# A change to a kernel

A Trainium2 kernel in raw Bass. Each change is traced through the code before it is run; then its result is given, and at the end why.

## The inputs

From the reference program:

~~~python
D_MODEL = 1024
BATCH = 1
SEQ = 256
DEPTH = 2
CTX_LEN = 256
GRID_W = 64
MLA_HEADS = 8
QK_NOPE_DIM = 64
QK_ROPE_DIM = 32
QK_HEAD_DIM = QK_NOPE_DIM + QK_ROPE_DIM
V_HEAD_DIM = 64
Q_LORA_RANK = 256
KV_LORA_RANK = 128
MLA_OUT = MLA_HEADS * V_HEAD_DIM
CONV_DIM = 512
CONV_K = 3
IN_SPLITS = [Q_LORA_RANK,
             Q_LORA_RANK + KV_LORA_RANK,
             Q_LORA_RANK + KV_LORA_RANK + QK_ROPE_DIM,
             Q_LORA_RANK + KV_LORA_RANK + QK_ROPE_DIM + CONV_DIM,
             Q_LORA_RANK + KV_LORA_RANK + QK_ROPE_DIM + 2 * CONV_DIM]
D_IN = Q_LORA_RANK + KV_LORA_RANK + QK_ROPE_DIM + 3 * CONV_DIM
KV_COL_START = Q_LORA_RANK
KV_COL_END = Q_LORA_RANK + KV_LORA_RANK + QK_ROPE_DIM
MIX_WIDTH = MLA_OUT + CONV_DIM
D_FF = 2816
N_MOD = 9
ROPE_BASE = 10000.0
EPS = 1e-6
Q_BLOCK = 128
ATTN_SCALE = 1.0 / math.sqrt(QK_HEAD_DIM)
HEAD_DIM = 64
ROPE_THETA = 10000.0
NEG_INF = -1e30
NA_HEADS = 8
NA_WIN_H = 8
NA_WIN_W = 16
DIFF_HEADS = 4
SWA_BLOCK = 128
def setup_inputs(seed=0):
    out = dict(first_inputs(seed))
    for name, value in second_inputs(seed + 1).items():
        if name != "x":
            out[name + "_2"] = value
    return out
def setup_inputs(seed=0):
    import zlib
    import numpy as np
    out = dict(_drawn_inputs(seed))
    spreads = {}
    factors = {'ctx': 3.274,
     'b_ada': 2.979,
     'q_norm_w': 8.0,
     'kv_norm_w': 8.0,
     'norm1_g_2': 5.319,
     'norm2_g_2': 4.097,
     'na_rpb_2': 8.0,
     'diff_lambda_2': 4.436,
     'diff_subln_g_2': 4.998,
     'swa_sink_2': 8.0}
    for name, (base, spread) in spreads.items():
        noise = np.random.default_rng([zlib.crc32(name.encode()), seed]).standard_normal(out[name].shape)
        drawn = base * np.exp(spread * noise) if base else spread * noise
        out[name] = __import__('jax').numpy.asarray(drawn.astype(out[name].dtype))
    for name, factor in factors.items():
        out[name] = (out[name] * factor).astype(out[name].dtype)
    return out
~~~

## The kernel

This version passes the check below. Parts that the changes do not touch are left out, as marked.

~~~python
from contextlib import ExitStack
from functools import lru_cache
import concourse.bass as bass
import numpy as np
from concourse import mybir
F32 = mybir.dt.float32
F32R = mybir.dt.float32r
U32 = mybir.dt.uint32
BF16 = mybir.dt.bfloat16
ALU = mybir.AluOpType
ACT = mybir.ActivationFunctionType
AX = mybir.AxisListType.X
P = 128
D = 1024
KC = D // P
TL, TC = 256, 256
T = TL + TC
LAT, CTX = slice(0, TL), slice(TL, T)
# ... lines 19 to 23 left out
QK, NOPE, ROPE, VD = 96, 64, 32, 64
# ... lines 25 to 36 left out
GRID = 64
NA_H, NA_W = 8, 16
HD = 64
# ... lines 40 to 42 left out
PH, NKEYS, TOPK = 8, 128, 16
# ... lines 44 to 53 left out
SUB = 8
BLOCK = 16
GROUP = 8
UP_BANKS = (0, 1, 6)
KEY_BANK, TURN_BANK = 2, 7
OUT_BANKS = 6
X_BANKS = ((0, 1), (6, 7))
WORK = 22016
# ... lines 62 to 80 left out
ORDER = {0: (3, 2, 0, 1), 1: (0, 1)}
PICKED = 3
DENSE = {0: 3 * P, 1: TL}
# ... lines 84 to 88 left out
def routing_units(l):
    tile, between, blocks = (16, 2, DENSE[0] // BLOCK) if l == 0 else (28, 4, DENSE[1] // BLOCK)
    first = tile * len(ORDER[l])
    tiles = [range(j * tile, j * tile + tile) for j in range(len(ORDER[l]))]
    gates = [range(first + b * between, first + b * between + between) for b in range(blocks)]
    return tiles, gates, range(first + blocks * between, NKEYS)
# ... lines 95 to 97 left out
def routing_panels(l):
    tiles, gates, rest = routing_units(l)
# ... lines 100 to 115 left out
def picked_places():
    tiles, gates, rest = routing_units(0)
# ... lines 118 to 121 left out
def picked_unit(place):
    kind, k, c = place
    tiles, gates, rest = routing_units(0)
# ... lines 125 to 145 left out
    before = [k for k in range(q) if row_buffer(k) == row_buffer(q)]
# ... lines 147 to 149 left out
    before = row_before(q)[0]
# ... lines 151 to 156 left out
def split_beside(l):
    tiles, gates, rest = routing_units(l)
    return [units[-1] for units in gates] if l == 1 else list(rest[1:-2:2])
# ... lines 160 to 167 left out
    before = 0 if l == 0 else NKEYS - len(split_beside(0))
# ... lines 169 to 176 left out
class Plan:
    def __init__(self):
# ... lines 179 to 203 left out
        for l, name in ((0, "even"), (1, "odd")):
# ... lines 205 to 215 left out
            for j in range(len(tiles)):
                self.key_unit[l, j] = self.use(name, f"peer_keys_{l}", 0, UNIT, 16 + keys[j] + 3)
                first = 0 if j == 0 else tiles[j - 1][keys_at(l, j - 1)] // 2
# ... lines 219 to 248 left out
class Steps:
    def __init__(self, eng, sem):
        self.eng, self.sem, self.n = eng, sem, 0
# ... lines 252 to 256 left out
    def link(self, ins):
        self.count(ins)
        self.wait()
def first_places():
    at, out = 0, []
    for first, last, width in PAIR_BLOCKS:
# ... lines 263 to 265 left out
def wait_for(eng, sem, value):
    if value > 0:
        eng.wait_ge(sem, value)
def spread(ap, axis, n):
    ap = ap.unsqueeze(axis)
    return ap.to_broadcast([n if i == axis else s for i, s in enumerate(ap.shape)])
def build(nc, d, out_dram, stop=None):
    plan = Plan()
    lay, n_params = param_layout()
    with ExitStack() as ctx:
        sb = lambda name, shape: ctx.enter_context(nc.sbuf_tensor(name, shape, F32))
        sem = lambda name: ctx.enter_context(nc.semaphore(name))
# ... lines 278 to 280 left out
        def high_low(name, shape, at, floats=0):
            return nc.alloc_sbuf_tensor_at(name, shape, F32R, offset=at + 4 * floats)
# ... lines 283 to 285 left out
        work, work_at = placed("work", [P, WORK])
        ring_low = high_low("weight_ring_low", [P, SLOTS, UNIT], ring_at)
        h_low = high_low("h_low", [P, KC, T], h_at)
# ... lines 289 to 300 left out
        ps = [ctx.enter_context(nc.psum_tensor(f"bank{b}", [P, 512], F32)) for b in range(BANKS)]
        gates_dram = nc.dram_tensor("gates", [T // BLOCK, P, NKEYS * BLOCK], F32, kind="Internal").ap()
# ... lines 303 to 362 left out
        lora_ready, conv_input, conv_ready = sem("lora_ready"), sem("conv_input"), sem("conv_ready")
        scores_done, max_ready, exp_done = sem("scores_done"), sem("max_ready"), sem("exp_done")
        probs_turned, turned_copied = sem("probs_turned"), sem("turned_copied")
        probs_joined = sem("probs_joined")
        outs_done, rows_ready = sem("outs_done"), sem("rows_ready")
        inverses_ready, pairs_scaled = sem("inverses_ready"), sem("pairs_scaled")
        inverses_turned, inverses_copied = sem("inverses_turned"), sem("inverses_copied")
# ... lines 370 to 376 stand in the diff
        gelu_ready = sem("gelu_ready")
        gelu_stored = [sem(f"gelu_stored{b}") for b in range(2)]
        gelu_loaded = [sem(f"gelu_loaded{b}") for b in range(4)]
        gate_spread, gate_copied, x_turned, final_loaded = sem("gate_spread"), sem("gate_copied"), sem("x_turned"), sem("final_loaded")
        final_added, final_weighted, final_squared, final_bias = (sem(f"final_{n}") for n in ("added", "weighted", "squared", "bias"))
        final_rooted, final_inverted, first_scaled, second_scaled = (sem(n) for n in ("final_rooted", "final_inverted", "first_scaled", "second_scaled"))
# ... lines 383 to 515 left out
        cand, cand2 = (work[:, pick_at2 + k * PH * SUMS:pick_at2 + (k + 1) * PH * SUMS].rearrange("p (h n) -> p h n", h=PH) for k in range(2))
        same = nc.alloc_sbuf_tensor_at("same", [P, PH, TOPK, TOPK], BF16, offset=work_at + 4 * pick_at2)
        keyed = nc.alloc_sbuf_tensor_at("keyed", [P, PH, TOPK, TOPK], BF16, offset=work_at + 4 * pick_at2 + 2 * PH * TOPK * TOPK)
        places = nc.alloc_sbuf_tensor_at("places", [P, 2, PH, TOPK], BF16, offset=work_at + 4 * (pick_at2 + HP * NKEYS))
# ... lines 520 to 525 left out
        routed = take(3, T)
        peer_high_at = 15744
        gelu_at = peer_high_at + KC * T
        gelu_parts = {l: work[:, gelu_at:gelu_at + 4 * t].rearrange("p (a b t) -> p a b t", a=2, b=2) for l, t in ((0, DENSE[0]), (1, T))}
        assert gelu_at + 4 * T <= WORK
        peer_h_high = high_low("peer_h_high", [P, KC, T], work_at, peer_high_at)
        query_w_high = high_low("query_w_high", [P, 2, UNIT], work_at, down_at)
# ... lines 533 to 541 stand in the diff
        gelu_far = h[:, 0:4, :].rearrange("p (a b) t -> p a b t", a=2)
        gates_size = DENSE[0] * GROUP
        gate_part = lambda at: work[:, at:at + gates_size].rearrange("p (b f k) -> p b f k", b=DENSE[0] // BLOCK, f=GROUP)
        gate_first = gate_part(0), gate_part(HP * T)
        near_at = gates_size
        gelu_nears[0] = work[:, near_at:near_at + 4 * DENSE[0]].rearrange("p (a b t) -> p a b t", a=2, b=2)
        first_low_at = near_at + 4 * DENSE[0]
        row0 = HP * T - HP * P - D
        assert first_low_at + DENSE[0] <= row0
        down_ats = {0: HP * T + gates_size, 1: down_at}
        down_highs = {l: high_low(f"down_high_{l}", [P, 2, 2, D], work_at, down_ats[l]) for l in range(2)}
        assert down_at + 4 * D <= peer_high_at
        hidden_high = high_low("hidden_high", [P, 2, 2, T], work_at, peer_high_at)
        hidden_low = high_low("hidden_low", [P, 2, 2, T], work_at, peer_high_at + 4 * T)
        first_hidden = high_low("first_hidden", [P, 4, TL], work_at, down_at + 4 * D)
        first_high = high_low("first_high", [P, DENSE[0]], work_at, down_ats[0] + 4 * D)
        first_low = high_low("first_low", [P, DENSE[0]], work_at, first_low_at)
        assert down_at + 4 * D + 4 * TL <= peer_high_at and down_ats[0] + 4 * D + DENSE[0] <= peer_high_at
# ... lines 560 to 606 left out
        def weight_unit(name, s, k):
            if name[:3] == "ffn":
                return plan.in_unit[name][k]
            first = dict(mix="in_{}", even="even_in", odd="odd_in", peer="peer_q_{}")[name.split("_")[0]]
# ... lines 611 to 742 left out
        def _(sp):
            first = lay["ident"][0]
            sp.dma_start(params[:, first:], d["params"][:, first:]).then_inc(params_loaded, 16)
            sp.dma_start(x[:, :, LAT], d["x"]).then_inc(x_loaded, 16)
# ... lines 747 to 756 left out
            def peer_loads(name, l, t):
                nt, b0, t0, p0 = t // P, at[name]["peer"], at[name]["ptile"], plan.panel0[name]
                t = DENSE[l]
                e0, blocks, stored0 = b0 * NKEYS, t // BLOCK, b0 * DENSE[0] // BLOCK
                gates, up = routing_units(l)[1], routing_panels(l)[2]
# ... lines 762 to 765 left out
                def store_gates(b):
                    sp.wait_ge(gates_copied, 4 * (stored0 + b + 1))
                    sp.dma_start(gates_dram[b], gate_tile[:, b % 2].rearrange("p f k -> p (f k)")).then_inc(gates_stored[b % 2], 16)
                def load_gelu(m):
                    sp.wait_ge(gelu_stored[m % 2], 16 * (b0 * PAIRS // 2 + m // 2 + 1))
                    dst = gelu_nears[l] if m % 4 < 2 else gelu_far
                    sp.dma_start(dst[:, m % 2, :, 0:t], gelu_dram[m, :, :, 0:t]).then_inc(gelu_loaded[m % 4], 16)
                def load_gates(g, half):
                    part = slice(half * blocks // 2, (half + 1) * blocks // 2)
                    src = gates_dram[part, :, g * GROUP * BLOCK:(g + 1) * GROUP * BLOCK].rearrange("b s k -> s b k")
                    sp.dma_start(gates_in(l, g)[:, part].rearrange("p b f k -> p b (f k)"), src).then_inc(gates_loaded[g % 2], 16)
# ... lines 777 to 781 left out
                for u in range(plan.up_unit[l, 0] + SLOTS, down0 + SLOTS):
# ... lines 783 to 787 left out
                    if u - SLOTS in pair_of:
# ... lines 789 to 795 left out
                        for half in range(2):
                            if kept == blocks and j == gates_kept + half + (1 if l == 1 else 2):
                                for b in range(2):
                                    sp.wait_ge(gates_stored[b], 16 * (stored0 + (blocks if l == 0 or half else blocks // 2)) // 2)
# ... lines 800 to 824 left out
            while u < len(plan.loads) and plan.loads[u][0] in names:
                name = plan.loads[u][0]
                if u == plan.in_unit["ffn1_0"][2]:
                    sp.dma_start(params[:, 0:first], d["params"][:, 0:first]).then_inc(tables_loaded, 16)
# ... lines 829 to 855 left out
        def _(pe):
            mm = nc.tensor.matmul
# ... lines 858 to 865 left out
            def first_products(name, s, blocks):
                r0, n0 = at[name]["rounds"], at[name]["normed"] - KC
                high, w_high = high_of(name)
# ... lines 869 to 1012 left out
            def out_product(name, t):
                b0, order, high = at[name]["parts"], parts_order(name), parts_high[name]
                p0, j0 = at[name]["pooled"], at[name]["pooled_proj"]
                def proj_ready(dc):
                    if dc < pooled_proj(name):
                        pe.wait_ge(proj_pooled, j0 + dc + 1)
                    else:
                        pe.wait_ge(proj_split, b0 - j0 + dc - pooled_proj(name) + 1)
                late = len(parts_of(name)[0][max(parts_of(name)[0])])
                def product(dc, places):
                    slot = proj_unit(name, dc) % SLOTS
                    for k in places:
# ... lines 1025 to 1027 left out
                        elif dc == 0 or k >= KC - late:
                            pe.wait_ge(parts_split, b0 - p0 + k - len(pooled_parts(name)) + 1)
# ... lines 1030 to 1045 left out
            def attention(name, beside_first_scores=lambda: None):
                jobs, dsts, subs = job_lists[name]
                n, m0, ns = 2 * len(jobs), at[name]["tile"], len(subs)
                def scores(i):
# ... lines 1050 to 1052 left out
                    mm(ps[m % 4][:, 0:j["nk"]], j["q"][q], j["k"], start=True, stop=True).then_inc(scores_done, 1)
# ... lines 1054 to 1132 left out
            def h_projections(name, s, specs, p=0):
                f0, r0 = at[name]["free"], at[name]["rounds"]
                high = high_of(name)[0]
# ... lines 1136 to 1150 left out
            def value_rows(name, s, k0, width, p, tiles, half=None, bank0=None):
                f0, r0, per = at[name]["free"], at[name]["rounds"], UNIT // width
                bank0 = p if bank0 is None else bank0
                high = high_of(name)[0]
# ... lines 1155 to 1221 left out
            def peer_stage(name, s):
# ... lines 1223 to 1226 left out
                t, b0 = DENSE[l], at[name]["peer"]
                blocks, e0, g0 = t // BLOCK, b0 * NKEYS, b0 * DENSE[0] // BLOCK
                tiles, gates, rest = routing_units(l)
                down_high = down_highs[l]
                def key_scores(j):
# ... lines 1232 to 1237 left out
                    for b in range(4):
                        for k in range(4):
                            hp = 4 * b + k
                            i = mm(ps[KEY_BANK + b][:, k * P:k * P + P], pq[:, tt, hp, :], block_of(u, hp), start=True, stop=True)
                        i.then_inc(panel_done, 1)
                def turn_h():
                    pe.wait_ge(keys_scored, 4 * (t0 + 1))
                    for k, part in enumerate((peer_h_high, h_low)):
                        for kc in range(KC):
                            i = nc.tensor.transpose(ps[KEY_BANK + 2 * k + kc // 4][:, kc % 4 * P:kc % 4 * P + P],
                                                    part[:, kc, picked_tokens].bitcast(F32), ident)
                    i.then_inc(h_turned, 1)
                def turn_picks(j, dense):
                    pe.wait_ge(picks_ready, t0 + j + 1)
                    wait_for(pe, routed_copied, r0 + dense)
                    for k in range(3):
                        i = nc.tensor.transpose(ps[TURN_BANK][:, k * P:k * P + P], picks[:, k].rearrange("p a b -> p (a b)"), ident)
                    i.then_inc(panel_done, 1)
# ... lines 1256 to 1261 stand in the diff
                        for k in range(4):
                            i = mm(ps[bank][:, k * P:k * P + P], second_mark[:, q % 2, 4 * c + k], first_mark[:, q % 2, 4 * c + k],
                                   start=True, stop=True)
                        i.then_inc(gates_done, 1)
                def up(n):
                    slot = plan.up_unit[l, n // 2] % SLOTS
                    if n in split_beside(l):
                        pe.wait_ge(up_split_dve, splits_before(l) + split_beside(l).index(n) + 1)
                    else:
                        pe.wait_ge(up_split, pool_splits(l, gates, n))
                    if n >= 3:
                        pe.wait_ge(gelu_ready, e0 + n - 2)
                    for kc in range(KC):
                        w = slice(n % 2 * D + kc * P, n % 2 * D + kc * P + P)
                        o = split_product(ps[UP_BANKS[n % 3]][:, 0:t], up_high[:, n % 3, kc * P:kc * P + P], ring_low[:, slot, w],
                                          peer_h_high[:, kc, 0:t], h_low[:, kc, 0:t], kc == 0, kc == KC - 1)
# ... lines 1278 to 1297 left out
                def rows_product(n, half, tiles=range(2)):
                    m, k, slot, high, low = down_parts(n)
# ... lines 1300 to 1304 left out
                def chunk_product(n, dc):
                    m, k, slot, high, low = down_parts(n)
# ... lines 1307 to 1358 left out
                pe.wait_ge(gates_copied, 4 * (g0 + blocks))
# ... lines 1360 to 1375 left out
        def _(act):
            A = nc.scalar.activation
            def round_unit(name, s, k):
# ... lines 1379 to 1384 left out
                A(unit_high(name, k), ring[:, u % SLOTS, :], ACT.Copy).then_inc(in_rounded, 1)
# ... lines 1386 to 1407 left out
            def norm_stage(name, s):
# ... lines 1409 to 1415 left out
                if "next" in s:
# ... lines 1417 to 1419 left out
                    high = high_of(s["next"][0])[0]
                    for kc in range(KC):
# ... lines 1422 to 1428 left out
                        A(high[:, kc, 0:t], h[:, kc, 0:t], ACT.Copy).then_inc(h_rounded, 1)
                    round_unit(*s["next"], 2)
            def ffn_stage(name, s):
                t, f0, p0 = s["t"], at[name]["ffn"] * FC, plan.panel0[name]
                o0, q0 = at[name]["ffn"] * KC, p0 + 2 * FC
                def round_out(v):
# ... lines 1435 to 1441 left out
                    A(out_part(v), ring[:, u % SLOTS, 0:FH * P], ACT.Copy).then_inc(out_rounded, 1)
                def round_chunk(f):
# ... lines 1444 to 1449 left out
                    A(ffn_high(f)[:, 0:t], ffn_hidden[:, f, 0:t], ACT.Copy).then_inc(ffn_rounded, 1)
# ... lines 1451 to 1484 left out
            def round_part(name, kc):
                w = T if name in ("mix_0", "even") else TL
                A(parts_high[name][:, kc, 0:w], h[:, kc, 0:w], ACT.Copy).then_inc(parts_rounded, 1)
            def round_proj(name, dc):
# ... lines 1489 to 1492 left out
                A(proj_weights(name, dc), ring[:, u % SLOTS, dc % 2 * D:dc % 2 * D + D], ACT.Copy).then_inc(proj_rounded, 1)
# ... lines 1494 to 1502 left out
            def attention(name):
# ... lines 1504 to 1527 left out
                def copy_inverses(p):
# ... lines 1529 to 1531 left out
                    A(rows_of(name)[:, p % 2].rearrange("p a b -> p (a b)"), ps[6 + p % 2][:, TL:2 * TL], ACT.Copy).then_inc(inverses_copied, 1)
                def copy_sub(q):
                    r = turns_before_sub(name, q)
                    act.wait_ge(probs_turned, r + 1)
                    A(subs[q], ps[4 + r % 2][:, 0:2 * P], ACT.Copy, scale=sub_gain).then_inc(turned_copied, 1)
# ... lines 1537 to 1578 left out
            def root(name, k, dst, panel, bank, cols, width):
                act.wait_ge(panel_done, plan.panel0[name] + panel + 1)
                A(dst, ps[bank][:, 0:cols], ACT.Sqrt, bias=eps[:, 0:1], scale=1.0 / width).then_inc(root_ready, 1)
            def mix_stage(name, s):
# ... lines 1583 to 1605 left out
                for tt in range(4):
                    act.wait_ge(panel_done, plan.panel0[name] + 28 + tt + 1)
                    A(mla_v[:, tt, :], ps[(28 + tt) % BANKS][:, :], ACT.Copy).then_inc(values_copied, 1)
# ... lines 1609 to 1615 left out
            def final_norm():
# ... lines 1617 to 1624 left out
                def scale_rows(tt):
# ... lines 1626 to 1628 left out
                    A(rows, rows, ACT.Copy, scale=row_scale[:, tt:tt + 1]).then_inc(first_scaled, 1)
# ... lines 1630 to 1636 left out
            def peer_stage(name, s):
                l, t, t0, p0 = s["l"], s["t"], at[name]["ptile"], plan.panel0[name]
                t, b0 = DENSE[l], at[name]["peer"]
                blocks, e0, g0 = t // BLOCK, b0 * NKEYS, b0 * DENSE[0] // BLOCK
                keys, picked, up, behind = routing_panels(l)
                tiles, gates, rest = routing_units(l)
                gelu_out, gate_tile, down_high = gelu_parts[l], gate_tiles[l], down_highs[l]
                def round_up(n):
# ... lines 1645 to 1648 left out
                    A(up_high[:, n % 3, :], ring[:, u % SLOTS, n % 2 * D:n % 2 * D + D], ACT.Copy).then_inc(up_rounded, 1)
                def gelu(n):
                    act.wait_ge(panel_done, p0 + 16 + up[n] + 1)
                    wait_for(act, gelu_stored[n // 2 % 2], 16 * (b0 * PAIRS // 2 + n // 4))
# ... lines 1653 to 1655 left out
                def copy_keys(tt):
                    for b in range(4):
                        act.wait_ge(panel_done, p0 + 16 + keys[tt] + b + 1)
                        A(sc[:, 4 * b:4 * b + 4, :].rearrange("p a b -> p (a b)"), ps[KEY_BANK + b][:, :], ACT.Copy).then_inc(keys_scored, 1)
                def copy_gates(q):
                    b = q // 2
                    if q % 2 == 0:
                        wait_for(act, gates_stored[b % 2], 16 * (g0 // 2 + b // 2))
                    for c in range(2 * (q % 2), 2 * (q % 2) + 2):
# ... lines 1665 to 1670 stand in the diff
                    round_up(n)
                def weigh_marks(q):
                    act.wait_ge(marks_ready, 2 * g0 + q + 1)
                    for k in range(SUB):
                        token = q * SUB + k
                        i = A(first_mark[:, q % 2, k, :], first_mark[:, q % 2, k, :], ACT.Copy, scale=routed[:, 2, token:token + 1])
                    i.then_inc(marks_weighted, 1)
                def copy_rows():
                    act.wait_ge(h_turned, 1)
                    for k in range(2):
                        A(picked_h[:, 4 * k:4 * k + 4, :], ps[KEY_BANK + k][:, :].rearrange("p (a b) -> p a b", a=4), ACT.Copy)\
                            .then_inc(rows_half, 1)
                copy_keys(0)
                for j, units in enumerate(tiles):
# ... lines 1685 to 1698 left out
                    A(routed[:, :, tt * P:tt * P + P], ps[TURN_BANK][:, 0:3 * P].rearrange("p (a b) -> p a b", b=P),
                      ACT.Copy).then_inc(routed_copied, 1)
                for b in range(blocks):
                    for q in range(2 * b, 2 * b + 2):
                        if l == 0 and q == 0:
                            weigh_marks(0)
                        for n in half_of(gates[b], q % 2):
# ... lines 1706 to 1712 stand in the diff
                    for b in range(2):
                        act.wait_ge(gates_stored[b], 16 * blocks // 2)
                ud, q0 = plan.unit0[f"down_{l}"], p0 + 16 + behind
                def round_pair(m):
                    u = ud + m
                    act.wait_ge(slot_full[u % SLOTS], 16 * (u // SLOTS + 1))
                    if m >= 2:
                        act.wait_ge(panel_done, q0 + m - 1)
                    for k in (1, 0):
                        A(down_high[:, m % 2, k, :], ring[:, u % SLOTS, k * D:k * D + D], ACT.Copy).then_inc(down_rounded, 1)
                def round_hidden(m, k):
                    act.wait_ge(hidden_made, e0 + 2 * m + k + 1)
                    A(hidden_parts(l, m, k)[0], gelu_in(l, m, k), ACT.Copy).then_inc(hidden_rounded, 1)
# ... lines 1726 to 1732 left out
                for m in range(1, PAIRS):
# ... lines 1734 to 1740 left out
                    if l == 1 and m == 10:
                        act.wait_ge(gate_spread, 1)
                        for k in range(2):
                            A(gate_row[:, half_cols(k)], ps[k][:, :], ACT.Copy).then_inc(gate_copied, 1)
# ... lines 1745 to 1766 left out
        def _(dve):
            V = nc.vector
            steps = Steps(dve, dve_step)
            link = steps.link
            bias_all = params[:, lay["b_ada"][0]:lay["b_ada"][0] + MODS]
            def take_rounds(name, rounds, first=0):
                for k, r in enumerate(rounds, first):
# ... lines 1774 to 1777 left out
                    V.tensor_tensor(tiles(mods[:, chunks, :]),
                                    ps[5 + m % 2][:, :].rearrange("p (c j r) -> p j c r", j=TILES, r=32)[:, :, :, 0:2],
                                    tiles(spread(bias_all[:, chunks], 2, 2)), ALU.add).then_inc(mods_ready, 1)
            def mods_stage(name, s):
# ... lines 1782 to 1785 left out
                V.tensor_tensor(h[:, 0, :], h[:, 0, :], h[:, 1, :], ALU.add).then_inc(squares_ready, KC)
# ... lines 1787 to 1797 left out
                V.scalar_tensor_tensor(gain1[:, 0, 0], m[:, 1], 1.0, spread(param("norm_w", l=2, n=3, c=KC)[:, 0, 0], 2, 2),
                                       ALU.add, ALU.mult).then_inc(gains_ready, 1)
# ... lines 1800 to 1826 left out
            def second_gains():
# ... lines 1828 to 1833 left out
                part = h[:, KC - 1, 0:2 * HD]
# ... lines 1835 to 1837 left out
                V.tensor_reduce(lam_tmp[:, 0:2], part.rearrange("p (a b) -> p a b", a=2), AX, ALU.add).then_inc(lam_sums, 1)
# ... lines 1839 to 1862 left out
            def norm_stage(name, s):
                t, tiles = s.get("t", TL), s.get("t", TL) // P
                r = ps[s["scale_bank"]][:, 0:t]
                first = s["before"] == "mods"
# ... lines 1867 to 1895 left out
            def join_squares(name, k):
                if name in norm_of and 1 <= k < KC - 1:
# ... lines 1898 to 1901 left out
                    V.tensor_tensor(total[:, 0:t], total[:, 0:t], squares_of(name, s, k)[:, 0:t], ALU.add).then_inc(squares_added, 1)
# ... lines 1903 to 1954 left out
            def split_part(name, kc):
                w = T if name in ("mix_0", "even") else TL
                dve.wait_ge(parts_rounded, at[name]["parts"] - at[name]["pooled"] + parts_order(name).index(kc) - len(pooled_parts(name)) + 1)
                V.tensor_tensor(h_low[:, kc, 0:w], h[:, kc, 0:w], parts_high[name][:, kc, 0:w].bitcast(F32), ALU.subtract)\
                    .then_inc(parts_split, 1)
            def split_proj(name, dc):
                slot, w = proj_unit(name, dc) % SLOTS, slice(dc % 2 * D, dc % 2 * D + D)
                dve.wait_ge(proj_rounded, at[name]["parts"] - at[name]["pooled_proj"] + dc - pooled_proj(name) + 1)
# ... lines 1963 to 1971 left out
            def attention(name, beside_first_scores=lambda: None):
                jobs, dsts, subs = job_lists[name]
                n, m0, ns = 2 * len(jobs), at[name]["tile"], len(subs)
                def maximum(i):
# ... lines 1976 to 1979 left out
                    if j["prep"]:
                        (kind, hd), cols = j["prep"], LAT
                        if kind == "na":
                            add = param("bias", h=NA_H, i=6, c=GRID)[:, hd, 2 - 2 * t:6 - 2 * t, :].rearrange("p i c -> p (i c)")
                        else:
                            add, cols = param("band", a=2, b=P)[:, t], slice((1 - t) * P, (2 - t) * P)
# ... lines 1986 to 1992 left out
                def join_probs(i):
                    m, nk = m0 + i, jobs[step_at(i)[0]]["nk"]
                    k, first, second = m % 8, probs[:, (m - 1) % 4, 0:nk], probs[:, m % 4, 0:nk]
# ... lines 1996 to 1999 left out
                    V.scalar_tensor_tensor(first, second, factor, first, ALU.mult, ALU.add).then_inc(probs_joined, 1)
# ... lines 2001 to 2066 left out
            def mix_stage(name, s):
# ... lines 2068 to 2070 left out
                for p, (dst, cols) in enumerate(((mla_cq[:, 0], t), (mla_cq[:, 1], t), (mla_ckv, T))):
                    arrived(name, p)
                    V.tensor_copy(dst[:, 0:cols], ps[p][:, 0:cols]).then_inc(bank_free, 1)
# ... lines 2074 to 2078 left out
                V.tensor_tensor(mla_kpe[pe_rows, LAT], a[pe_rows], b[pe_rows], ALU.add).then_inc(bank_free, 1)
# ... lines 2080 to 2126 left out
            def rotated_chunks(name, s, p, dst, chunks, ctx_too, scale=1.0):
                last = 9 if name == "even" else 5
                for c in range(chunks):
# ... lines 2130 to 2133 left out
                    V.tensor_tensor(dst[:, c, LAT], a, b, ALU.add).then_inc(bank_free, 1)
# ... lines 2135 to 2138 left out
            def copied_panels(name, p, dsts, s=None, shift=0):
                for k, dst in enumerate(dsts):
# ... lines 2141 to 2144 left out
                    V.tensor_copy(dst, src).then_inc(bank_free, 1)
# ... lines 2146 to 2174 left out
            def final_norm(last_panel):
                def add_rows(tt, half):
                    rows, cols = sum_rows[:, tt, half_cols(half)], half_cols(half)
                    link(V.tensor_tensor(rows, ps[2 + 2 * tt + half][:, :], gate_row[:, cols], ALU.mult))
                    V.tensor_tensor(rows, rows, ps[X_BANKS[tt][half]][:, :], ALU.add).then_inc(final_added, 1)
# ... lines 2180 to 2199 left out
                V.tensor_scalar(row_bias, row_squares[:, 0:2], 1.0 / D, EPS, ALU.mult, ALU.add).then_inc(final_bias, 1)
# ... lines 2201 to 2204 left out
            def peer_stage(name, s):
# ... lines 2206 to 2214 left out
                b0, e0, r0 = at[name]["peer"], at[name]["peer"] * NKEYS, at[name]["rtile"]
                blocks, g0 = DENSE[l] // BLOCK, b0 * DENSE[0] // BLOCK
                gates, behind = routing_units(l)[1], routing_panels(l)[3]
# ... lines 2218 to 2235 left out
                def make_rows():
                    dve.wait_ge(rows_half, 2)
                    for k in range(2):
                        part = picked_h[:, 4 * k:4 * k + 4, :]
                        i = V.tensor_tensor(part, part, ps[KEY_BANK + 2 + k][:, :].rearrange("p (a b) -> p a b", a=4), ALU.add)
                    i.then_inc(rows_made, 1)
                def subtract(dst, src, high):
                    return V.tensor_tensor(dst, src, high.bitcast(F32), ALU.subtract)
                for j, tt in enumerate(ORDER[l]):
# ... lines 2245 to 2288 left out
                    V.tensor_tensor(soft, f16, f16[:, :, 0:1].to_broadcast([P, PH, TOPK]), ALU.subtract).then_inc(softmax_in, 1)
# ... lines 2290 to 2297 left out
                    for m in range(2):
                        link(V.tensor_tensor(same[:, :, :, :], spread(places[:, m], 2, TOPK), spread(pick_table[:, m], 1, PH), ALU.is_equal))
                        beside_routing()
                        link(V.tensor_tensor(keyed[:, :, :, :], same[:, :, :, :], spread(idx[:, :, m, :], 3, TOPK), ALU.mult))
                        if m == 0 and j - (l == 0) > 0:
                            dve.wait_ge(routed_copied, r0 + j - (l == 0))
                        link(V.tensor_reduce(picks[:, m], keyed.rearrange("p h a k -> p h k a"), AX, ALU.add))
                    beside_routing()
                    dve.wait_ge(softmax_out, t0 + j + 1)
                    link(V.tensor_reduce(soft_sum, soft, AX, ALU.add))
                    link(V.reciprocal(soft_inv, soft_sum))
                    if dense:
                        V.tensor_tensor(picks[:, 2], soft, spread(soft_inv, 2, TOPK), ALU.mult).then_inc(picks_ready, 1)
                        continue
                    first_key, second_key = (picks[:, m].rearrange("p a b -> p (a b)") for m in range(2))
                    link(V.scalar_tensor_tensor(pick_at_f, first_key, float(NKEYS), second_key, ALU.mult, ALU.add))
                    V.tensor_copy(pick_index, pick_at_f).then_inc(index_ready, 1)
                    V.tensor_tensor(pick_gates.rearrange("p (a b) -> p a b", a=PH), soft, spread(soft_inv, 2, TOPK), ALU.mult).then_inc(picks_ready, 1)
                dve.wait_ge(routed_copied, r0 + DENSE[l] // P)
                def marks(q):
# ... lines 2318 to 2341 stand in the diff
                ud, q0 = plan.unit0[f"down_{l}"], p0 + 16 + behind
                def weigh(m):
                    for k in range(2):
                        n = 2 * m + k
                        g = n // GROUP
                        if n % GROUP == 0:
                            dve.wait_ge(gates_loaded[g % 2], 32 * (b0 * (NKEYS // GROUP // 2) + g // 2 + 1))
                        if k == 0:
                            dve.wait_ge(gelu_loaded[m % 4], 16 * (b0 * (PAIRS // 4) + m // 4 + 1))
                        hidden = gelu_in(l, m, k).rearrange("p (b c) -> p b c", c=BLOCK)
                        V.tensor_tensor(hidden, hidden, gates_in(l, g)[:, :, n % GROUP, :], ALU.mult).then_inc(hidden_made, 1)
                def split_hidden(m, k):
                    dve.wait_ge(hidden_rounded, e0 + 2 * m + k + 1)
                    high, low = hidden_parts(l, m, k)
                    subtract(low, gelu_in(l, m, k), high).then_inc(hidden_ready, 1)
                def split_down(m):
                    slot = (ud + m) % SLOTS
                    dve.wait_ge(down_rounded, e0 + 2 * m + 2)
                    subtract(ring_low[:, slot, 0:D], ring[:, slot, 0:D], down_highs[l][:, m % 2, 0, :]).then_inc(down_split_dve, 1)
# ... lines 2361 to 2405 left out
        def _(pool):
            G = nc.gpsimd
            steps = Steps(pool, pool_step)
            def mix_stage(name, s):
# ... lines 2410 to 2419 left out
                for k, src, dst in ((0, dict(b=-1), dict(a=1)), (2, dict(a=1), dict(b=-1))):
                    for c, n in segments:
                        part = conv_part[:, 0:TL - 1]
# ... lines 2423 to 2429 left out
            def mixer_stage(name, s):
                ns, b0, j0 = len(job_lists[name][2]), at[name]["pooled"], at[name]["pooled_proj"]
                pairs, w = parts_of(name)[0], T if name == "even" else TL
                def make_proj(dc):
# ... lines 2434 to 2436 left out
                    high = proj_weights(name, dc)
                    G.tensor_copy(high, ring[:, slot, cols]).then_inc(proj_begun, 1)
                    pool.wait_ge(proj_begun, j0 + dc + 1)
                    G.tensor_tensor(ring_low[:, slot, cols], ring[:, slot, cols], high.bitcast(F32), ALU.subtract).then_inc(proj_pooled, 1)
                def make_part(kc):
                    k, high = parts_order(name).index(kc), parts_high[name][:, kc, 0:w]
                    G.tensor_copy(high, h[:, kc, 0:w]).then_inc(parts_begun, 1)
                    pool.wait_ge(parts_begun, b0 + k + 1)
                    G.tensor_tensor(h_low[:, kc, 0:w], h[:, kc, 0:w], high.bitcast(F32), ALU.subtract).then_inc(parts_pooled, 1)
# ... lines 2446 to 2460 left out
            def peer_stage(name, s):
                l, b0 = s["l"], at[name]["peer"]
                e0 = b0 * NKEYS
                def gather(q):
                    before, n = row_before(q)
                    pool.wait_ge(index_ready, 1)
                    if before is not None:
                        pool.wait_ge(picked_done, before + 1)
                    elif row_buffer(q) > 2 * ROW_BUFFERS:
                        for b in range(2):
                            pool.wait_ge(gates_stored[b], 16 * (DENSE[0] // BLOCK) // 2)
                    k, rows = q % SLOT_PICKS, d["up_rows"] if q < SLOT_PICKS else d["down_rows"]
# ... lines 2473 to 2478 stand in the diff
                        w = slice(n % 2 * D, n % 2 * D + D)
# ... lines 2480 to 2485 stand in the diff
                ud = plan.unit0[f"down_{l}"]
                for m in range(PAIRS):
                    slot = (ud + m) % SLOTS
                    pool.wait_ge(down_rounded, e0 + 2 * m + 1)
                    G.tensor_tensor(ring_low[:, slot, D:], ring[:, slot, D:], down_highs[l][:, m % 2, 1, :].bitcast(F32), ALU.subtract)\
                        .then_inc(down_split, 1)
# ... lines 2492 to 2496 left out
                if l == 0:
                    after, norm = norm_of[name]
                    total = squares_of(after, norm, 0)
                    for k in range(1, POOLED + 1):
# ... lines 2501 to 2503 left out
                        G.tensor_tensor(total, total, squares_of(after, norm, k), ALU.add).then_inc(squares_pooled, 1)
            none = lambda name, s: None
            G.memset(ones[:, :], 1.0).then_inc(ones_ready, 1)
# ... lines 2507 to 2523 left out
def lay_out(a):
# ... lines 2525 to 2530 left out
    def tokens(v):
# ... lines 2532 to 2540 left out
    every = np.concatenate([w[l].T for w in (a["w_ada"], a["w_mod_2"]) for l in range(2)])
    d["mod_w"] = every[P * PER_ROUND * len(EARLY):].reshape(-1, 2, P, D).transpose(0, 2, 1, 3).reshape(-1, P, UNIT)
    n_kv = QRANK + KVRANK
    for l in range(2):
# ... lines 2545 to 2552 left out
        low = n_kv - NOPE + np.arange(P)
# ... lines 2554 to 2592 left out
    part = {}
# ... lines 2594 to 2636 left out
~~~

## The check

Each version is built for the chip and then run in the instruction-level simulator with its race detector on. The run must end, and the outputs must be finite and agree with the reference within bounds. A version can fail by a data race, a semaphore race, a deadlock, NaN or inf, wrong values, a read of memory that it has not written, or a refusal by the build. The simulator fills memory that was never written with NaN and refuses most reads of bytes that still belong to an earlier tile.

## Change 1, to the kernel above

~~~diff
--- before.py
+++ after.py
@@ -370,7 +370,8 @@
         sub_squared, sub_rooted, sub_scaled = sem("sub_squared"), sem("sub_rooted"), sem("sub_scaled")
         keys_scored, keys_read, picks_ready = sem("keys_scored"), sem("keys_read"), sem("picks_ready")
         softmax_in, softmax_out, routed_copied = sem("softmax_in"), sem("softmax_out"), sem("routed_copied")
-        marks_ready, marks_weighted = sem("marks_ready"), sem("marks_weighted")
+        marks_ready, marks_weighted, marks_high = sem("marks_ready"), sem("marks_weighted"), sem("marks_high")
+        gates_begun, gates_parted = sem("gates_begun"), sem("gates_parted")
         gates_done, gates_copied = sem("gates_done"), sem("gates_copied")
         gates_stored = [sem(f"gates_stored{b}") for b in range(2)]
         gates_loaded = [sem(f"gates_loaded{b}") for b in range(2)]
@@ -533,9 +534,17 @@
         up_high = high_low("up_high", [P, 3, D], params_at, lay["bias"][0])
         take = scratch()
         first_mark, second_mark = take(2, SUB, P), take(2, SUB, P)
+        mark_rows = high_low("mark_rows", [P, 2, SUB, P], work_at, 2 * SUB * P)
+        gate_high, gate_low = high_low("gate_high", [P, TL], work_at)[:, :], ps[TURN_BANK][:, 0:TL]
+        mark_pairs = [part[:, :, TL:T].rearrange("p t (a k) -> p t a k", a=2) for part in (peer_h_high, h_low)]
+        assert SUB == KC and TL == 2 * P
         gate_tiles = {1: take(2, NKEYS, BLOCK)}
         at8 = lambda n: work[:, HP * T:HP * T + n]
         gate_tiles[0] = at8(2 * NKEYS * BLOCK).rearrange("p (a b c) -> p a b c", a=2, b=NKEYS)
+        def half_gates(q, e):
+            k0 = q % 2 * SUB + 2 * e
+            parts = ps[KEY_BANK + e][:, :].rearrange("p (t a k) -> p a k t", a=2, k=P)
+            return gate_tiles[1][:, q // 2 % 2, :, k0:k0 + 2], (parts[:, 0], parts[:, 1])
         take = scratch()
         gate_rest = take(2, T // BLOCK, GROUP, BLOCK)
         gelu_nears = {1: take(2, 2, T)}
@@ -1256,6 +1265,14 @@
                 def gate_half(q):
                     b = q // 2
                     pe.wait_ge(marks_weighted, 2 * g0 + q + 1)
+                    if l == 1:
+                        for c in range(2):
+                            wait_for(pe, gates_copied, 4 * g0 + 2 * (q - 1) + c + 1)
+                            for k in range(4 * c, 4 * c + 4):
+                                i = mm(ps[KEY_BANK + k // 2][:, k % 2 * TL:k % 2 * TL + TL], mark_rows[:, q % 2, k],
+                                       mark_pairs[q % 2][:, k].rearrange("p a k -> p (a k)"), start=True, stop=True)
+                            i.then_inc(gates_done, 1)
+                        return
                     for c in range(2):
                         bank = KEY_BANK + 2 * (q % 2) + c
                         wait_for(pe, gates_copied, 4 * (g0 + b - 1) + 2 * (q % 2) + c + 1)
@@ -1665,6 +1682,15 @@
                         act.wait_ge(gates_done, 4 * (g0 + b) + c + 1)
                         A(gate_tile[:, b % 2, :, 4 * c:4 * c + 4], ps[KEY_BANK + c][:, :].rearrange("p (t k) -> p k t", k=P),
                           ACT.Copy).then_inc(gates_copied, 1)
+                def begin_gates(q):
+                    if q % 2 == 0:
+                        wait_for(act, gates_stored[q // 2 % 2], 16 * (g0 // 2 + q // 4))
+                    for c in range(2):
+                        act.wait_ge(gates_done, 4 * g0 + 2 * q + c + 1)
+                        for e in range(2):
+                            dst, (high, low) = half_gates(q, 2 * c + e)
+                            i = A(dst, high, ACT.Copy)
+                        i.then_inc(gates_begun, 1)
                 for k in range(3, 8):
                     round_unit(name, s, k)
                 for n in range(3):
@@ -1706,7 +1732,10 @@
                             gelu(n)
                         if l == 0 and q + 1 < 2 * blocks:
                             weigh_marks(q + 1)
-                        copy_gates(q)
+                        if l == 0:
+                            copy_gates(q)
+                        else:
+                            begin_gates(q)
                 for n in rest[:-2]:
                     gelu(n)
                 if l == 0:
@@ -2318,24 +2347,48 @@
                     wait_for(dve, gates_done, 4 * g0 + 2 * (q - 1))
                     tokens = slice(q * SUB, q * SUB + SUB)
                     every = spread(turn_iota, 1, SUB)
-                    V.tensor_tensor(second_mark[:, q % 2], every, spread(routed[:, 1, tokens], 2, P), ALU.is_equal)
-                    first = first_mark[:, q % 2]
+                    V.tensor_tensor((second_mark if l == 0 else mark_rows)[:, q % 2], every, spread(routed[:, 1, tokens], 2, P), ALU.is_equal)
+                    first = first_mark[:, q % 2] if l == 0 else mark_pairs[q % 2][:, :, 1]
                     V.tensor_tensor(first, every, spread(routed[:, 0, tokens], 2, P), ALU.is_equal).then_inc(marks_ready, 1)
-                    if l == 0:
-                        return
-                    dve.wait_ge(marks_ready, 2 * g0 + q + 1)
-                    V.tensor_tensor(first, first, spread(routed[:, 2, tokens], 2, P), ALU.mult).then_inc(marks_weighted, 1)
+                def part_gates():
+                    link(V.tensor_copy(gate_high, routed[:, 2, LAT]))
+                    subtract(gate_low, routed[:, 2, LAT], gate_high).then_inc(gates_parted, 1)
+                def low_marks(q):
+                    dve.wait_ge(gates_parted, 1)
+                    dve.wait_ge(marks_high, q + 1)
+                    low = mark_pairs[q % 2][:, :, 1]
+                    V.tensor_tensor(low, low.bitcast(F32), spread(gate_low[:, q * SUB:q * SUB + SUB], 2, P), ALU.mult).then_inc(marks_weighted, 1)
+                def join_gates(q):
+                    for c in range(2):
+                        dve.wait_ge(gates_begun, 2 * q + c + 1)
+                        for e in range(2):
+                            dst, (high, low) = half_gates(q, 2 * c + e)
+                            o = V.tensor_tensor(dst, dst, low, ALU.add)
+                        o.then_inc(gates_copied, 1)
                 def split_up(n):
                     slot = plan.up_unit[l, n // 2] % SLOTS
                     w = slice(n % 2 * D, n % 2 * D + D)
                     dve.wait_ge(up_rounded, e0 + n + 1)
                     subtract(ring_low[:, slot, w], ring[:, slot, w], up_high[:, n % 3, :]).then_inc(up_split_dve, 1)
+                if l == 1:
+                    part_gates()
                 marks(0)
+                if l == 1:
+                    marks(1)
+                    low_marks(0)
+                    split_up(split_beside(l)[0])
+                    low_marks(1)
                 for q in range(2 * blocks):
-                    if q + 1 < 2 * blocks:
+                    if l == 0 and q + 1 < 2 * blocks:
                         marks(q + 1)
-                    if l == 1 and q % 2 == 0:
-                        split_up(split_beside(l)[q // 2])
+                    if l == 1:
+                        if q + 2 < 2 * blocks:
+                            marks(q + 2)
+                        join_gates(q)
+                        if q % 2 and q + 1 < 2 * blocks:
+                            split_up(split_beside(l)[(q + 1) // 2])
+                        if q + 2 < 2 * blocks:
+                            low_marks(q + 2)
                     if l == 0:
                         for c in range(1 + q % 2):
                             picked_product(picked_at["half", q, c])
@@ -2473,6 +2526,15 @@
                     G.indirect_dma_start(picked_row(q), None, rows, bass.IndirectOffsetOnAxis(ap=pick_index[:, k:k + 1], axis=0))\
                         .then_inc(rows_gathered[row_buffer(q)], 16)
                 beside = split_beside(l)
+                gates = routing_units(l)[1]
+                mark_behind = {gates[q // 2][2 * (q % 2) + (q == 0)]: q for q in range(2 * len(gates))} if l == 1 else {}
+                def high_marks(q):
+                    g0 = b0 * DENSE[0] // BLOCK
+                    pool.wait_ge(marks_ready, 2 * g0 + q + 1)
+                    pool.wait_ge(gates_parted, 1)
+                    pair = mark_pairs[q % 2]
+                    G.tensor_tensor(pair[:, :, 0], pair[:, :, 1].bitcast(F32), spread(gate_high[:, q * SUB:q * SUB + SUB].bitcast(F32), 2, P), ALU.mult)\
+                        .then_inc(marks_high, 1)
                 for n in range(NKEYS):
                     if n not in beside:
                         slot = plan.up_unit[l, n // 2] % SLOTS
@@ -2480,6 +2542,8 @@
                         pool.wait_ge(up_rounded, e0 + n + 1)
                         G.tensor_tensor(ring_low[:, slot, w], ring[:, slot, w], up_high[:, n % 3, :].bitcast(F32), ALU.subtract)\
                             .then_inc(up_split, 1)
+                    if n in mark_behind:
+                        high_marks(mark_behind[n])
                     for q in range(SLOT_PICKS):
                         if l == 0 and gathered_behind(q) == n:
                             gather(q)
~~~

### Trace

1. The hunks, in order.
   - Semaphores `marks_high`, `gates_begun`, `gates_parted` are added.
   - `mark_rows` (F32R, work floats 2048–4095), `gate_high` (work floats 0–255), `gate_low` (bank 7, columns 0–255), `mark_pairs` (columns 256–511 of `peer_h_high` and `h_low`) and `half_gates` are added.
   - PE `gate_half`, layer 1: F32R matmuls, 256 columns wide, into banks 2–5.
   - ACT `begin_gates`: copies the high sums into the gate tile. ACT's loop picks it for layer 1.
   - DVE: `marks` retargeted; `part_gates`, `low_marks`, `join_gates` added; `split_up` moved.
   - Pool: `high_marks` behind chosen units.

2. Shapes. `assert SUB == KC and TL == 2 * P` holds: 8 = 8 and 256 = 256. Each `mark_pairs` part is [128, 8, 2, 128]. In `half_gates`, 512 columns with a=2, k=128 give t=2, so `parts[:, 0]` is [128, 128, 2], the shape of `gate_tiles[1][:, b, :, k0:k0+2]`. PE puts token k in bank 2+k//2 at column k%2*256, high then low. For k=5 that is bank 4, column 256; `half_gates(q, 2)` reads bank 4 and writes token columns 4 and 5 of the half. The indices agree.

3. Engine legality. Pool reads `mark_pairs` and `gate_high`, all SBUF. `gate_low` in PSUM is touched only by DVE, in fp32, as a single PSUM tensor input; the Trainium skill's PSUM page allows one such input and forbids Pool any. PE writes fp32 in runs of 256 columns within one bank. Both matmul operands are F32R. The second `start=True` in a bank clears bits and not data, and nothing accumulates, so the first result stays readable.

4. Do the new names overlie live bytes? `take` gives `first_mark` 0–2047 and `second_mark` 2048–4095, with gate tiles at 4096–8191. Layer 1 no longer uses `first_mark` or `second_mark`, so `gate_high` and `mark_rows` lie in dead room. `part_gates` runs where `marks(0)` stood, after `dve.wait_ge(routed_copied, r0 + DENSE[l] // P)`, so the earlier contents are as finished as they were for the old write. In layer 1, `up` reads columns 0:256 only, so columns 256–511 of `peer_h_high` and `h_low` are free of it.

5. Are these bytes overwritten early? `load_gates` writes work from float 0 while `half == 0` asks for only half the stores. The condition `kept == blocks` suggests every store was issued first, and `store_gates` waits `gates_copied` up to 4*(24+16)=160. That count needs `join_gates(31)`, hence PE's last read, `low_marks(31)` and Pool's last read of `gate_high`. `load_gelu` writes only columns 0:t. The lines that place its calls are left out, but columns 256 and up are not among its targets.

6. Bank 7. `turn_picks` writes it and ACT copies it into `routed`; the DVE wait on `routed_copied` comes before `subtract(gate_low, ...)`. Ups use banks 0, 1 and 6, and the gates use 2–5. `X_BANKS` names bank 7 for the final part; PE's `pe.wait_ge(gates_copied, 4 * (g0 + blocks))` is printed later in the stage, although the turn that fills bank 7 is itself left out.

7. Counts with g0=24 and 32 halves. `marks_ready` enters at 48, and half q makes it 49+q, as Pool waits. `marks_weighted` is 49+q, as PE waits. `gates_done` gains 2 per half from 96; `begin_gates` waits 96+2q+c+1, and `marks(q)` waits 96+2(q-1), meaning half q-2 is done. `gates_copied` gains 2 per half; PE waits 96+2(q-1)+c+1, meaning the join of q-1 on this bank pair: 95 and 96 for q=0, 157 and 158 for q=31. `store_gates` waits 96+4(b+1), two halves. All agree. ACT's layer 0 increments of `gates_copied` end long before DVE's, since layer 1 follows them.

8. Is every access to a mark ordered? `marks(q)` writes the low half and `mark_rows` after PE finished q-2. Pool waits `marks_ready`, reads the low half and writes the high half; PE's old read is covered transitively. `low_marks` waits `marks_high`, so its in-place product comes after Pool's read and its own earlier write. `link` completes `gate_high` before `gate_low` is formed, and both consumers wait `gates_parted`. Closed.

9. Can two engines meet in one PSUM bank? For half q, c=0, PE fills banks 2 and 3; ACT reads them after `gates_done`; DVE reads them after `gates_begun`; PE returns after `gates_copied`. ACT may be on 4 and 5 while DVE is on 2 and 3, which are different banks. The tile write by ACT waits `gates_stored[q//2%2]` at 16*(12+q//4): the count for b-2. DVE's write comes after ACT's through `gates_begun`. The `i`/`o` increments sit on the last of two instructions, and the skill states that ACT and DVE queues are strict FIFO.

10. Deadlock. Gate units start at 56. `mark_behind` gives q=0 at 57, q=1 at 58, q=2 at 60, q=3 at 62, and q=31 at 118. Unit 57 is split by Pool once ACT has rounded it, which the three `up_high` buffers permit after up 54. So `low_marks(0)` does not need `gate_half(0)`. `split_up(59)` needs buffer 59%3 back from up 56. It stands after `low_marks(0)`, so a gate half issued before up 56 does not block it.

11. Could Pool block at unit 60 on `marks(2)`? That needs `gate_half(0)`, which needs only `low_marks(0)`. Ups through 60 are already split, so PE can reach it. DVE's trip q=0 then joins half 0 after `begin_gates(0)`, which follows gelu 57, and `low_marks(2)` needs Pool's 60, whose buffer up 57 frees.

12. Trip q=1: `marks(3)` needs gate half 1, whose banks `join_gates(0)` freed; `join_gates(1)` follows gelu 59. `split_up(63)` needs up 60, which Pool split before its mark wait; gate half 2, if PE runs it first, has `low_marks(2)` and `join_gates(1)` already. `low_marks(3)` needs Pool's 62, freed by up 59. A middle trip repeats this by four units. At q=30 and 31 no new marks are asked; Pool's last mark is behind 118. The lookahead lines of ACT's `gelu` and the PE loop are left out; any order near the old pairing of two ups per half works.

13. DVE splits: old q even gave indices 0 to 15; now index 0 comes before the loop and (q+1)//2 for q=1..29 gives 1 to 15. None is lost, and the order is kept.

14. Values. A one-hot times high or low is a plain selection, and high plus low rejoin in fp32; several picks meeting one key sum in PSUM. Only the low part is rounded again, a negligible error.

15. Weighing: no printed line yields a fault. The riskiest access is DVE's in-place `low_marks` on bytes that Pool reads, closed by `dve.wait_ge(marks_high, q + 1)`. What remains is the interleave with the unseen PE loop and the semaphore total. The forecast is a pass.

Verdict before the run: it passes the check (chance of passing: 80 in 100).

### Result

The version passed the check. It also gave the right result on a Trainium2 chip.

## Why change 1 passed

A near version read memory that it had not written, or went out of bounds:

~~~text
RuntimeError: Attempt to read data for sbuf tensor work (id: 9) accessed memory that's potentially conflicting with
  - gate_rounded_39950 (line 282, 
~~~

From that version to this one:

~~~diff
--- before.py
+++ after.py
@@ -536,5 +536,5 @@
         first_mark, second_mark = take(2, SUB, P), take(2, SUB, P)
         mark_rows = high_low("mark_rows", [P, 2, SUB, P], work_at, 2 * SUB * P)
-        gate_high, gate_low = work[:, 0:TL], ps[TURN_BANK][:, 0:TL]
+        gate_high, gate_low = high_low("gate_high", [P, TL], work_at)[:, :], ps[TURN_BANK][:, 0:TL]
         mark_pairs = [part[:, :, TL:T].rearrange("p t (a k) -> p t a k", a=2) for part in (peer_h_high, h_low)]
         assert SUB == KC and TL == 2 * P
@@ -2352,7 +2352,6 @@
                     V.tensor_tensor(first, every, spread(routed[:, 0, tokens], 2, P), ALU.is_equal).then_inc(marks_ready, 1)
                 def part_gates():
-                    rounded = high_low("gate_rounded", [P, TL], work_at)
-                    link(V.tensor_copy(rounded[:, :], routed[:, 2, LAT]))
-                    subtract(gate_low, routed[:, 2, LAT], rounded[:, :]).then_inc(gates_parted, 1)
+                    link(V.tensor_copy(gate_high, routed[:, 2, LAT]))
+                    subtract(gate_low, routed[:, 2, LAT], gate_high).then_inc(gates_parted, 1)
                 def low_marks(q):
                     dve.wait_ge(gates_parted, 1)
@@ -2535,5 +2534,5 @@
                     pool.wait_ge(gates_parted, 1)
                     pair = mark_pairs[q % 2]
-                    G.tensor_tensor(pair[:, :, 0], pair[:, :, 1].bitcast(F32), spread(gate_high[:, q * SUB:q * SUB + SUB], 2, P), ALU.mult)\
+                    G.tensor_tensor(pair[:, :, 0], pair[:, :, 1].bitcast(F32), spread(gate_high[:, q * SUB:q * SUB + SUB].bitcast(F32), 2, P), ALU.mult)\
                         .then_inc(marks_high, 1)
                 for n in range(NKEYS):
~~~

The easiest place to break was the name under which the rounded gates are read. The near version wrote them through `rounded = high_low("gate_rounded", [P, TL], work_at)` inside `part_gates`, while Pool's `high_marks` read them through `gate_high = work[:, 0:TL]`. The message reports that read of tensor `work` as "potentially conflicting with" `gate_rounded_39950`: the bytes at `work_at` belonged to the later tensor, and the read came under the older one. The rule comes from the message and from the check's statement that the simulator refuses most reads of bytes that still belong to an earlier tile.

This version makes one tensor, `high_low("gate_high", [P, TL], work_at)[:, :]`. DVE writes it in `link(V.tensor_copy(gate_high, routed[:, 2, LAT]))`, `subtract` reads it, and Pool reads that same tensor through `.bitcast(F32)`. Order is kept by `gates_parted`, which is raised after the linked copy and awaited by Pool before each product. `mark_rows` and `mark_pairs` likewise are written and read under one name each.

The handshake `marks_ready`, `marks_high`, `marks_weighted`, and the bank order `gates_done`, `gates_begun`, `gates_copied`, hold by the counts printed. The chip's right result is a separate observation.

The trace in hindsight. The forecast was right. Steps 7 to 9 decided it: with 24 blocks from layer 0, PE's wait for half 0 is 95 and 96, `store_gates` ends at 160, and ACT and DVE meet each bank in turn. The near version's danger, a read under another name, got no step of its own; step 4 settled only that the room is dead.

Step 10 is right in "Unit 57 is split by Pool": `split_beside(1)` is `units[-1]` of each gate block, so 59, 63 and on go to DVE, and 57 is Pool's. Steps 5, 6, 11 and 12 leaned on left-out lines of the loads, the turns and the PE loop. The pass settles the doubt over that interleave for the simulator.

To carry over. When a change lays a new tensor over a shared work area, check that each reader on every engine uses the tensor that was written, not an older view of the same bytes, and that a semaphore raised after the write is awaited before the read.
